# A change to a kernel

A Trainium2 kernel in raw Bass. Each change is traced through the code before it is run; then its result is given, and at the end why.

## The inputs

From the reference program:

~~~python
D_MODEL = 1024
BATCH = 1
SEQ = 256
DEPTH = 1
HEAD_DIM = 64
DILATED_GROUPS = ((128, 1), (512, 4), (2048, 16))
N_DIL = len(DILATED_GROUPS)
HEADS_PER_GROUP = 8
N_ATTN_HEADS = N_DIL * HEADS_PER_GROUP
ATTN_WIDTH = N_ATTN_HEADS * HEAD_DIM
ATTN_OUT_WIDTH = HEADS_PER_GROUP * HEAD_DIM
ATTN_BLOCK = 128
N_REL_BUCKETS = 32
REL_MAX_DISTANCE = 2048
D_INNER = 2 * D_MODEL
SSM_HEAD_DIM = 64
N_SSM_HEADS = D_INNER // SSM_HEAD_DIM
N_SSM_GROUPS = 4
HEADS_PER_SSM_GROUP = N_SSM_HEADS // N_SSM_GROUPS
D_STATE = 128
CONV_WIDTH = 4
SSD_CHUNK = 128
XBC_WIDTH = D_INNER + 2 * N_SSM_GROUPS * D_STATE
N_BRANCHES = 2
D_FF = -(-8 * D_MODEL // (3 * 256)) * 256
IN_PROJ_WIDTH = 3 * ATTN_WIDTH + D_INNER + XBC_WIDTH + N_SSM_HEADS + N_BRANCHES * D_MODEL
EPS = 1e-6
DEPTH_2 = 4
GRID_W = 64
CTX_LEN = 256
N_MIXERS = 3
D_FF_2 = 4 * D_MODEL
GLA_HEADS = 4
GLA_KEY_DIM = D_MODEL // 2
GLA_VAL_DIM = D_MODEL
GLA_DK = GLA_KEY_DIM // GLA_HEADS
GLA_DV = GLA_VAL_DIM // GLA_HEADS
def setup_inputs(seed=0):
    out = dict(first_inputs(seed))
    for name, value in second_inputs(seed + 1).items():
        if name != "x":
            out[name + "_2"] = value
    return out
def setup_inputs(seed=0):
    import zlib
    import numpy as np
    out = dict(_drawn_inputs(seed))
    spreads = {}
    factors = {'norm1_w': 2.782,
     'conv_b': 3.427,
     'ssm_norm_w': 4.72,
     'norm2_w': 3.795,
     'g_norm_mix_2': 5.091,
     'g_norm_mlp_2': 3.401,
     'gla_b_g_2': 4.261,
     'gla_g_head_2': 8.0,
     'conv_b_pw1_2': 43.289,
     'conv_b_dw_2': 37.326,
     'conv_ln_g_2': 43.538,
     'conv_ln_b_2': 178.795,
     'conv_b_pw2_2': 64.0,
     'attn_g_q_2': 28.379,
     'attn_g_k_2': 25.991,
     'd_skip': 2.9}
    for name, (base, spread) in spreads.items():
        noise = np.random.default_rng([zlib.crc32(name.encode()), seed]).standard_normal(out[name].shape)
        drawn = base * np.exp(spread * noise) if base else spread * noise
        out[name] = __import__('jax').numpy.asarray(drawn.astype(out[name].dtype))
    for name, factor in factors.items():
        out[name] = (out[name] * factor).astype(out[name].dtype)
    return out
~~~

## The kernel

This version passes the check below. Parts that the changes do not touch are left out, as marked.

~~~python
from contextlib import ExitStack
import numpy as np
import concourse.bass as bass
from concourse import mybir
F32 = mybir.dt.float32
F32R = mybir.dt.float32r
ALU = mybir.AluOpType
ACT = mybir.ActivationFunctionType
AX = mybir.AxisListType
P = 128
D = 1024
KC = D // P
S = 256
T2 = 2 * S
# ... lines 15 to 17 left out
RAW = 4
SPL = 2
MODU = 24
GAPM = 6
HD = 64
GROUP_HEADS = 8
DILATIONS = (1, 4, 16)
NG = len(DILATIONS)
BUCKETS = 32
# ... lines 27 to 29 left out
DI = 2 * D
SSM_HEADS = DI // HD
SSM_G = 4
NST = 128
XBC = DI + 2 * SSM_G * NST
FF = 2816
FC = FF // P
XC = XBC // P
LAYERS = 4
FF2 = 4 * D
GH = 4
DV = 256
GCH = 64
# ... lines 43 to 48 left out
    at, n = {}, 0
    for name, w in items:
        at[name] = (n, w)
        n += w
    return at, n
VEC, NVEC = layout([
# ... lines 55 to 59 left out
CST, NCST = layout([("ident", P), ("ones", P), ("tri", P), ("blocks", P), ("causal", GCH), ("anticausal", GCH),
# ... lines 61 to 88 left out
    rel = np.zeros((BUCKETS, 384 + NG * 384), np.float32)
# ... lines 90 to 107 left out
class Role:
    def __init__(self, eng, sems):
        self.eng, self.sems, self.n = eng, sems, {}
    def value(self, key):
        return self.n.get(key, 0)
    def next(self, name, k=1, key=None):
        key = key or "w " + name
        self.n[key] = self.n.get(key, 0) + k
        return self.sems[name], self.value(key)
    def made(self, name, k=1):
        self.n["m " + name] = self.n.get("m " + name, 0) + k
        return self.sems[name], k
    def answered(self, made, taken):
        return self.sems[taken], self.value("m " + made)
    def own(self, name):
        return self.sems[name], self.value("m " + name)
SEMS = (["raw_loaded%d" % i for i in range(RAW)] + [
    "first_loaded", "params_loaded", "tables_loaded", "x_loaded", "ctx_loaded", "first_summed", "rel_table", "rel_stored", "rel_loaded0", "rel_loaded1", "wg2_loaded",
    "rope_loaded", "result_ready", "stored",
# ... lines 127 to 133 stand in the diff
    "spread_ready", "gap_ready", "decay_ready", "spread_exp", "mix_ready", "y_ready", "y_taken",
    "zg_ready", "z_ready", "zlog_ready", "cum_ready", "expb_ready", "gaps_ready", "kd_exp", "kd_ready",
# ... lines 136 to 139 left out
def unit_plan():
    u = []
    def run(what, n):
        u.extend((what, k) for k in range(n))
# ... lines 144 to 153 stand in the diff
    for p, n in enumerate((8, 8, 6)):
        run(("ffn_in", p), n)
# ... lines 156 to 174 left out
    ring = []
# ... lines 176 to 190 left out
def mod_beside(what, k):
# ... lines 192 to 195 left out
    if isinstance(what, tuple) and isinstance(what[0], tuple) and what[0][1] < LAYERS - 1 and what[1] < 2:
        (kind, layer), p = what
        n = 8 * p + (4 if kind == "mlp_out" else 0) + k
# ... lines 199 to 204 stand in the diff
    split = [p for p, (what, k) in enumerate(ring) if not is_mod(what)]
    plain = [p for p, (what, k) in enumerate(ring) if is_mod(what)]
    at = {}
# ... lines 208 to 214 left out
def place(nc, ctx):
    b = Buffers()
    def sb(stack, name, shape, dt=F32):
        return stack.enter_context(nc.sbuf_tensor(name, shape, dt))
    b.vec = sb(ctx, "vec", [P, NVEC])
    b.cst = sb(ctx, "cst", [P, NCST])
    b.raw = [sb(ctx, f"raw{i}", [P, KC, UC]) for i in range(RAW)]
    b.whi = [sb(ctx, f"whi{i}", [P, KC, UC], F32R) for i in range(SPL)]
    b.wlo = [sb(ctx, f"wlo{i}", [P, KC, UC], F32R) for i in range(SPL)]
    b.x = sb(ctx, "x", [P, KC, T2])
    b.part = [sb(ctx, f"part{i}", [P, T2]) for i in range(4)]
    b.rstd = sb(ctx, "rstd", [P, T2])
    b.cond = sb(ctx, "cond", [P, KC, 32])
    b.modrow = sb(ctx, "modrow", [P, UC])
    b.mod = [sb(ctx, f"mod{i}", [P, 2 * MODC]) for i in range(2)]
    b.modg = [sb(ctx, f"modg{i}", [P, 2 * KC * 2]) for i in range(2)]
    b.sg = [sb(ctx, f"sg{i}", [P, T2]) for i in range(2)]
# ... lines 232 to 251 stand in the diff
            b.xdt = sb(st, "xdt", [P, 2, DI])
            b.dt = sb(st, "dt", [P, 8, 2, SSM_HEADS])
# ... lines 254 to 259 left out
            b.big = [sb(st, f"big{n}", [P, DI // P, S], F32R) for n in ("hi", "lo")]
            b.ssm_out = sb(st, "ssm_branch_out", [P, KC, S])
    b.xn = [sb(ctx, f"xn{n}", [P, KC, T2], F32R) for n in ("hi", "lo")]
    with ExitStack() as st:
        b.hid = [sb(st, f"hid{n}", [P, KC, T2], F32R) for n in ("hi", "lo")]
# ... lines 265 to 271 left out
        two = lambda name, shape: [[sb(st, f"{name}{i}{j}", shape) for j in range(2)] for i in range(2)]
# ... lines 273 to 282 left out
    with ExitStack() as st:
# ... lines 284 to 287 left out
        b.pt = [[sb(st, f"pt{i}{j}", [P, 4, P]) for j in range(2)] for i in range(2)]
# ... lines 289 to 294 stand in the diff
    return b.gqk[:, GH + h, :].rearrange("p (a t) -> p a t", t=P) if d else b.kdt0[h % 2][:]
# ... lines 296 to 300 left out
PAIR_STEPS = [(j, qt) for j in range(QH // 2) for qt in (0, 2, 1, 3)]
SCORE_BANKS, TURNED_BANKS, VALUE_BANKS = ((0, 1), (6, 7)), (4, 5), (2, 3)
def loads(nc, b, dram, R, sp):
# ... lines 304 to 306 left out
    sp.dma_start(b.cst[:, o:o + w], dram["cst"][:, o:o + w]).then_inc(R.sems["first_loaded"], 16)
    sp.dma_start(b.vec[:, 0:KC], dram["vec"][:, 0:KC]).then_inc(R.sems["first_loaded"], 16)
    wall, ring = dram["wall"], dram["ring"]
    split, plain, at = places(ring)
    for pos in range(len(ring)):
        if pos >= RAW:
            before = pos - RAW
            if is_mod(ring[before][0]):
                sp.wait_ge(R.sems["mod_rows"], plain.index(before) + 1)
            else:
                sp.wait_ge(R.sems["lo_ready"], split.index(before) + 1)
        sp.dma_start(b.raw[pos % RAW][:].rearrange("p k n -> p (k n)"), wall[pos]) \
            .then_inc(R.sems[f"raw_loaded{pos % RAW}"], 16)
        if pos == 1:
            sp.dma_start(b.vec[:, KC:NVEC], dram["vec"][:, KC:NVEC]).then_inc(R.sems["params_loaded"], 16)
            sp.dma_start(b.cst[:, 0:o], dram["cst"][:, 0:o]).then_inc(R.sems["params_loaded"], 16)
            sp.dma_start(b.cst[:, o + w:NCST], dram["cst"][:, o + w:NCST]).then_inc(R.sems["params_loaded"], 16)
# ... lines 324 to 329 stand in the diff
    sp.wait_ge(R.sems["stored"], 16)
def products(nc, b, R, pe, ring):
    mm = nc.tensor.matmul
    g = {"chunks": 0, "unit": 0, "norms": 0, "mods": 0}
    split, plain, at = places(ring)
    bank = b.bank
    cst = lambda name: b.cst[:, CST[name][0]:CST[name][0] + CST[name][1]]
    ident, ones, tri = cst("ident"), cst("ones"), cst("tri")
    def three(out, w, x, first, last):
        (wh, wl), (xh, xl) = w, x
        mm(out, wh, xh, start=first, stop=False)
        mm(out, wh, xl, start=False, stop=False)
        return mm(out, wl, xh, start=False, stop=last)
    def unit(x, t, kc=KC, k0=0, tokens_out=False, fresh=False, single=False,
# ... lines 344 to 346 left out
        for c in range(1 if single else 2):
# ... lines 348 to 357 left out
            else:
                tiles = t // P // 2
# ... lines 360 to 374 left out
            pe.wait_ge(R.sems["chunk_taken"], g["chunks"] - 1)
# ... lines 376 to 384 left out
    def mods(layer, n, bank_of_sums, first):
        for _ in range(n):
            m = g["mods"]
            pos = plain[m]
# ... lines 389 to 401 left out
    def mod_sums(m, layer, bank_of_sums, first):
        pe.wait_ge(R.sems["mod_rows_taken"], m + 1)
        for c in range(2):
            o = UC + 4 * (m - MODU * layer - first) + 2 * c
            last = mm(bank_of_sums[:, o:o + 2], b.modrow[:, c * P:(c + 1) * P], cst("strips"), start=True, stop=True)
        last.then_inc(*R.made("mod_ready"))
    def stage(n, x, t, fresh=False, beside=None, between=None, **kw):
        for k in range(n):
            what, number = ring[split[g["unit"]]]
            unit(x, t, fresh=fresh and k == 0, between=between and (lambda: between(k)), **kw)
            if beside:
# ... lines 413 to 421 stand in the diff
        g["norms"] += 1
# ... lines 423 to 425 left out
        mm(bank[4][:, 0:t], ones, b.part[(n - 1) % 2][:, 0:t], start=False, stop=True).then_inc(*R.made("sum_ready"))
# ... lines 427 to 432 left out
    stage(6, b.xn1, S, fresh=True)
# ... lines 434 to 436 left out
    for gr in range(NG):
        last = mm(bank[(4, 6, 7)[gr]][0:GROUP_HEADS, 0:384], b.relb[:, gr * GROUP_HEADS:(gr + 1) * GROUP_HEADS],
                  b.rel[:, 0:384], start=True, stop=True)
# ... lines 440 to 501 stand in the diff
        mm(bank[6][:, ct * 64:ct * 64 + 32], tri, b.dt[:, 2, ct, :], start=True, stop=True)
# ... lines 503 to 509 stand in the diff
    for gr in range(SSM_G):
# ... lines 511 to 513 left out
    pe.wait_ge(*R.next("state_taken", SSM_G))
    spread = [5, 6]
    def spread_sums(n):
        ct, quad = n // 8, n % 8
# ... lines 518 to 526 left out
    for ct in range(2):
# ... lines 528 to 535 stand in the diff
            n = ct * 8 + quad
            if quad < 7:
                spread_sums(n + 1)
            pe.wait_ge(*R.next("mix_ready"))
            if n >= 2:
                pe.wait_ge(*R.next("y_taken"))
            for h in range(4):
# ... lines 543 to 546 left out
                if ct:
                    last = mm(out, b.state1[:, head // 8, (head % 8) * HD:(head % 8 + 1) * HD],
# ... lines 549 to 555 stand in the diff
    stage(4, b.big, S, k0=KC, fresh=True)
    stage(8, b.xn1, S)
    stage(4, b.big, S, fresh=True)
    norm_sum(S)
    for p, n in enumerate((8, 8, 6)):
        stage(n, b.xn1, S, fresh=(p == 0))
        stage(4, b.big, S, kc=n, fresh=True)
# ... lines 563 to 587 left out
        def turn(h, c, tiles, out):
            for tt in tiles:
                last = nc.tensor.transpose(out[:, tt * P:(tt + 1) * P], b.go[:, tt, c * P:(c + 1) * P], ident)
            last.then_inc(*R.made("ot_ready"))
# ... lines 592 to 598 left out
        stage(1, b.xn, T2, fresh=True, single=True)
        pe.wait_ge(R.sems["chunk_taken"], 2 * at[("gla_qk", i // 3)])
        stage(4, b.xn, T2, beside=first_gates)
        stage(4, b.xn, T2, tokens_out=True, beside=first_weights)
        for _ in slow_unit(b.xn, t):
            pass
        pe.wait_ge(R.sems["chunk_taken"], 2 * at[("gla_r", i // 3)])
# ... lines 606 to 663 left out
        pe.wait_ge(R.sems["chunk_taken"], 2 * at[("gla_out", i // 3)])
        stage(4, b.xn, t, fresh=True)
    def conv():
        def depthwise(k):
            pe.wait_ge(R.sems["chunk_taken"], 2 * (at["pw1"] + k + 1))
# ... lines 669 to 689 left out
        stage(8, b.xn, T2, fresh=True, between=join_before, beside=depthwise_before)
# ... lines 691 to 697 left out
        stage(4, b.xn, T2, fresh=True)
# ... lines 699 to 730 left out
        def turn(n):
            tiles = 4 if PAIR_STEPS[n][1] < 2 else 2
            for odd in range(2):
                pe.wait_ge(*R.next("diag_ready"))
                if n:
                    pe.wait_ge(*R.next("turned_taken"))
                for i in range(tiles):
                    last = mm(bank[TURNED_BANKS[odd]][:, i * P:(i + 1) * P],
                              b.prob[n % 2][odd][:, i * P:(i + 1) * P], b.diag[n % 2][odd][:], start=True, stop=True)
                last.then_inc(*R.made("turned_ready"))
        def values(n):
            j, qt = PAIR_STEPS[n]
            tiles = range(4) if qt < 2 else range(2, 4)
            pe.wait_ge(R.sems["turned_taken"], turned_before + 2 * (n + 1))
            if n % 4 == 0 and j >= 2:
                pe.wait_ge(R.sems["part_lo"], parts_before + j - 1)
            for i, kt in enumerate(tiles):
                for odd in range(2):
                    base = HD * odd
                    last = mm(bank[VALUE_BANKS[j % 2]][base:base + HD, qt * P:(qt + 1) * P],
                              b.av[:, kt, (j // 2) * HD:(j // 2 + 1) * HD], b.pt[n % 2][odd][:, i, :],
                              start=(i == 0), stop=(i == len(tiles) - 1))
            last.then_inc(*R.made("values_ready"))
        stage(2, b.xn, T2, fresh=True, beside=heads_before)
        stage(1, b.xn, T2, tokens_out=True, beside=lambda k: heads_before(2))
        stage(4, b.xn, T2, beside=lambda k: heads_before(3 + k))
        pe.wait_ge(R.sems["chunk_taken"], 2 * at["att_out"])
# ... lines 758 to 775 left out
        stage(4, b.xn, T2, fresh=True)
# ... lines 777 to 797 left out
def splits_and_functions(nc, b, R, act, ring):
    fn = nc.scalar.activation
    g = {"unit": 0, "taken": 0, "part": 0}
    blocks, plain, at = places(ring)
    bank = b.bank
    def tables():
        nc.scalar.preload_act_table_set("natural_log_exp_and_others")
    def split():
        u = g["unit"]
        pos = blocks[u]
        act.wait_ge(R.sems[f"raw_loaded{pos % RAW}"], 16 * (pos // RAW + 1))
        if u >= SPL:
            act.wait_ge(*R.next("chunk_ready", 2, "hl_free"))
        nc.scalar.copy(b.whi[u % SPL][:], b.raw[pos % RAW][:]).then_inc(*R.made("hi_ready"))
        g["unit"] += 1
    def part(dst, src=None, width=None, by_chunk=None):
        if by_chunk is None:
            act.wait_ge(*R.next("part_ready"))
        else:
            act.wait_ge(R.sems["chunk_taken"], by_chunk)
        src = b.part[g["part"] % 4][:, 0:width] if src is None else src
        nc.scalar.copy(dst, src).then_inc(*R.made("part_hi"))
        g["part"] += 1
    def chunk():
        act.wait_ge(*R.next("chunk_ready", 1, "evac"))
    def room():
        act.wait_ge(R.sems["chunk_taken"], R.value("evac") + (-2))
    def stage(n, body=None, last=False):
        for k in range(n):
            if not (last and k == n - 1):
                split()
            if body is None:
                R.n["evac"] = R.n.get("evac", 0) + 2
            else:
                body(k)
            g["taken"] += 1
    def bank_of(c):
        return bank[2 * (g["taken"] % SPL) + c]
# ... lines 836 to 839 left out
    def squares(src, t, n=KC):
        act.wait_ge(*R.next("norm_input"))
        act.wait_ge(R.sems["part_lo"], R.value("m part_hi"))
        for c in range(n):
            square(c, src(c), t)
# ... lines 845 to 848 left out
                act.wait_ge(R.sems["chunk_taken"], R.value("evac"))
                square(2 * k + c, b.x[:, 2 * k + c, 0:t], t)
        return body
    def rstd(t, width):
# ... lines 853 to 865 left out
    act.wait_ge(R.sems["dve_step"], 1)
    act.wait_ge(R.sems["x_loaded"], 16)
    for c in range(KC):
        if c >= 4:
            act.wait_ge(*R.next("first_summed"))
        fn(b.part[c % 4][:, 0:S], b.x[:, c, 0:S], ACT.Square).then_inc(*R.made("square_ready"))
    rstd_of(S, D)
    split()
    for c in range(KC):
        part(b.xn1[0][:, c, :], width=S)
    act.wait_ge(R.sems["params_loaded"], 48)
# ... lines 877 to 898 stand in the diff
            n, w, bias = 2 * (k % 2) + c, VEC["conv_w"][0] + 4 * (2 * k + c) + 3, VEC["conv_b"][0] + 2 * k + c
            chunk()
# ... lines 901 to 918 left out
    fn(ab, ab, ACT.Exp, scale=-1.0).then_inc(*R.made("act_step"))
    act.wait_ge(*R.own("act_step"))
    fn(ab, ab, ACT.Ln, bias=1.0).then_inc(*R.made("dt_log"))
    act.wait_ge(*R.next("toend_in"))
    fn(b.dt[:, 6, 0, :], b.dt[:, 6, 0, :], ACT.Exp).then_inc(*R.made("toend_exp"))
    for n in range(16):
        act.wait_ge(*R.next("gap_ready"))
        fn(b.gap[n % 2][:], b.gap[n % 2][:], ACT.Exp).then_inc(*R.made("decay_ready"))
        if n >= 8:
            fn(b.part[n % 2][:], bank[5 + n % 2][:], ACT.Exp).then_inc(*R.made("spread_exp"))
    def gates(k):
        for c in range(2):
# ... lines 931 to 939 stand in the diff
    stage(8)
# ... lines 941 to 960 left out
    def operand_parts(i, which, t):
        for c in range(KC):
            act.wait_ge(*R.next("part_ready"))
            p = b.part[g["part"] % 4]
            for s in range(t // S):
                o, sc, sh = s * S, 2 * (which * KC + c) + s, 2 * (3 * which * KC + c) + s
                fn(p[:, o:o + S], p[:, o:o + S], ACT.Identity, scale=b.modg[i % 2][:, sc:sc + 1],
                   bias=b.mod[i % 2][:, sh:sh + 1]).then_inc(*R.made("act_step"))
# ... lines 969 to 1109 left out
                act.wait_ge(R.sems["chunk_taken"], R.value("evac"))
# ... lines 1111 to 1113 left out
        def exponent(n):
            nk = T2 if PAIR_STEPS[n][1] < 2 else S
            act.wait_ge(*R.next("neg_max"))
            for odd in range(2):
                col = 2 * (n % 2) + odd
                fn(b.prob[n % 2][odd][:, 0:nk], bank[SCORE_BANKS[n % 2][odd]][:, 0:nk], ACT.Exp,
                   bias=b.small[:, 20 + col:21 + col], scale=HD ** -0.5,
                   accum_out=b.small[:, 24 + col:25 + col]).then_inc(*R.made("exp_ready"))
# ... lines 1122 to 1167 left out
def halves_and_mixes(nc, b, R, pool, ring, dram):
    tt = nc.gpsimd.tensor_tensor
    g = {"part": 0}
    split, plain, at = places(ring)
    def part(hi, lo, src=None, width=None):
        pool.wait_ge(*R.next("part_hi"))
        src = b.part[g["part"] % 4][:, 0:width] if src is None else src
        tt(lo, src, hi, ALU.subtract).then_inc(*R.made("part_lo"))
        g["part"] += 1
# ... lines 1177 to 1188 left out
    def parts(n, pair, t):
# ... lines 1190 to 1192 left out
    parts(KC, b.xn1, S)
    pool.wait_ge(R.sems["rel_table"], 1)
# ... lines 1195 to 1209 stand in the diff
        last = tt(b.gap[n % 2][:], b.gap[n % 2][:], b.cbm[:, gr:gr + 1, :].to_broadcast([P, 4, P]), ALU.mult)
        if ct:
# ... lines 1212 to 1218 stand in the diff
        for c in range(4 * gr, 4 * gr + 4):
            part(b.big[0][:, c, 0:S], b.big[1][:, c, 0:S], width=S)
# ... lines 1221 to 1231 left out
            pool.wait_ge(R.sems["chunk_taken"], 2 * at[("gla_g1", i // 3)])
# ... lines 1233 to 1251 left out
            pool.wait_ge(R.sems["chunk_taken"], 2 * at["att_k"] + 2)
# ... lines 1253 to 1258 left out
def vectors(nc, b, R, dve, ring):
    ttn, sct, stt, cp = nc.vector.tensor_tensor, nc.vector.tensor_scalar, nc.vector.scalar_tensor_tensor, \
        nc.vector.tensor_copy
    g = {"unit": 0, "taken": 0, "part": 0, "rows": 0}
    blocks, plain, at = places(ring)
    bank = b.bank
    def vec(name, c=0, w=1):
        o = VEC[name][0]
        if isinstance(c, int):
            return b.vec[:, o + c:o + c + w]
        return b.vec[:, bass.ds(c + o, w)]
    def cst(name):
        return b.cst[:, CST[name][0]:CST[name][0] + CST[name][1]]
    def at_chunk(buf, c):
        if isinstance(c, int):
            return buf[:, c, :]
        return buf[:, bass.ds(c, 1), :].rearrange("p a t -> p (a t)")
    def step(ins):
        ins.then_inc(*R.made("dve_step"))
        dve.wait_ge(*R.own("dve_step"))
    def split():
        u = g["unit"]
        dve.wait_ge(*R.next("hi_ready"))
        ttn(b.wlo[u % SPL][:], b.raw[blocks[u] % RAW][:], b.whi[u % SPL][:], ALU.subtract).then_inc(*R.made("lo_ready"))
        g["unit"] += 1
    def part(width):
        if g["part"] >= 4:
            dve.wait_ge(*R.next("part_lo"))
        g["part"] += 1
        return b.part[(g["part"] - 1) % 4][:, 0:width]
# ... lines 1289 to 1291 left out
    def chunk():
        dve.wait_ge(*R.next("chunk_ready"))
    def bank_of(c):
        return bank[2 * (g["taken"] % SPL) + c]
    def stage(n, body, last=False):
        for k in range(n):
            if not (last and k == n - 1):
                split()
            what, number = ring[blocks[g["taken"]]]
            body(k)
            g["taken"] += 1
# ... lines 1303 to 1311 stand in the diff
        if m:
            dve.wait_ge(R.sems["mod_ready"], m)
        cp(b.modrow[:], bank_of_rows[:, 0:UC]).then_inc(*R.made("mod_rows_taken"))
        g["rows"] += 1
    def take_mods(layer, k, n, sums):
        dve.wait_ge(R.sems["mod_ready"], MODU * layer + k + n)
        m = b.mod[layer % 2][:].rearrange("p (m s) -> p m s", s=2)
        ttn(m[:, 2 * k:2 * (k + n), :], sums[:, UC + 4 * k:UC + 4 * (k + n)].rearrange("p (m s) -> p m s", s=2),
            vec("b_mod", layer * MODC + 2 * k, 2 * n).unsqueeze(2).to_broadcast([P, 2 * n, 2]), ALU.add) \
            .then_inc(*R.made("mod_taken"))
        if k + n == MODU:
            dve.wait_ge(*R.own("mod_taken"))
            for which, name in enumerate(("g_mix", "g_mlp")):
                sc = m[:, (1 + 3 * which) * KC:(2 + 3 * which) * KC, :]
                stt(b.modg[layer % 2][:].rearrange("p (n c s) -> p n c s", n=2, s=2)[:, which, :, :], sc, 1.0,
                    vec(name, layer * KC, KC).unsqueeze(2).to_broadcast([P, KC, 2]), ALU.add, ALU.mult) \
                    .then_inc(*R.made("dve_step"))
            dve.wait_ge(*R.own("dve_step"))
# ... lines 1330 to 1366 left out
    stage(6, take_to(b.qk, S, reverse=True))
    dve.wait_ge(*R.next("rel_rows"))
    for gr in range(NG):
        last = ttn(b.reltab[:, gr, :], bank[(4, 6, 7)[gr]][0:GROUP_HEADS, 0:384],
                   b.rel[0:GROUP_HEADS, 384 * (gr + 1):384 * (gr + 2)], ALU.add)
    last.then_inc(*R.made("rel_table"))
    stage(6, take_to(b.qk, S, off=12))
    def take_v(k):
        for c in range(2):
            chunk()
            dst = b.v[:, c, k * UC:(k + 1) * UC] if isinstance(k, int) else b.v[:, c, bass.ds(k * UC, UC)]
# ... lines 1378 to 1425 stand in the diff
    def conv4(k):
        for tap in range(3):
            for c in range(2):
                n, ch = 2 * (k % 2) + c, 2 * k + c
# ... lines 1430 to 1432 left out
                elif tap == 1:
                    dve.wait_ge(R.sems["chunk_taken"], R.value("m chunk_taken") + (c - 1))
                else:
                    dve.wait_ge(R.sems["dve_step"], R.value("m dve_step") + (c - 1))
                ins = stt(b.cacc[n][:], b.cin[n][:, tap:tap + S], vec("conv_w", ch * 4 + tap), b.cacc[n][:],
                          ALU.mult, ALU.add)
                ins.then_inc(*R.made(("chunk_taken", "dve_step", "conv_ready")[tap]))
        if k:
            conv_out(k - 1)
# ... lines 1442 to 1449 stand in the diff
        for c in range(2):
# ... lines 1451 to 1454 left out
    dve.wait_ge(*R.own("chunk_taken"))
    lin, ab = b.dt[:, 0, :, :], b.dt[:, 1, :, :]
    stt(ab, lin, -1.0, lin, ALU.mult, ALU.max).then_inc(*R.made("dt_abs"))
    dve.wait_ge(*R.next("dt_log"))
    step(stt(b.dt[:, 3, :, :], lin, 0.0, ab, ALU.max, ALU.add))
    for ct in range(2):
        last = stt(b.dt[:, 2, ct, :], b.dt[:, 3, ct, :], -1.0, b.dt[:, 7, 0, :], ALU.mult, ALU.mult)
    last.then_inc(*R.made("dta_ready"))
    for ct in range(2):
        for gr in range(SSM_G):
# ... lines 1465 to 1471 left out
        last = cp(b.dt[:, 4 + s, :, :], bank[6][:, 0:128].rearrange("p (c s h) -> p s c h", c=2, s=2)[:, s, :, :])
# ... lines 1473 to 1478 left out
    for gr in range(SSM_G):
# ... lines 1480 to 1489 left out
    def gap(n):
        ct, quad = n // 8, n % 8
# ... lines 1492 to 1499 left out
    for n in range(16):
        if n < 15 and n != 7:
            gap(n + 1)
        ct, quad = n // 8, n % 8
# ... lines 1504 to 1530 stand in the diff
            chunk()
            o = b.ssm_out[:, 2 * (k % 4) + c, :]
            if k < 4:
                cp(o, bank_of(c)[:, 0:S]).then_inc(*R.made("chunk_taken"))
            else:
                ttn(o, bank_of(c)[:, 0:S], o, ALU.add).then_inc(*R.made("chunk_taken"))
    stage(8, take_ssm)
    dve.wait_ge(*R.own("chunk_taken"))
    def take_gates(k):
        for c in range(2):
            R.n["w chunk_ready"] += 1
            dve.wait_ge(*R.next("gate_ready"))
            ch = 2 * (k % 4) + c
# ... lines 1544 to 1578 left out
        for _ in range(2 if ahead else 0):
# ... lines 1580 to 1853 left out
        def pair(j):
            dve.wait_ge(*R.next("values_ready", 4))
            cp(part(T2), bank[VALUE_BANKS[j % 2]][:]).then_inc(*R.made("part_ready"))
# ... lines 1857 to 1897 left out
    ring = unit_plan()
    reltab = nc.dram_tensor("relative_offsets", [GROUP_HEADS, NG, 384], F32, kind="Internal").ap()
# ... lines 1900 to 1903 left out
        sems = {n: ctx.enter_context(nc.semaphore(n)) for n in SEMS}
# ... lines 1905 to 1940 left out
    vec = np.concatenate([cols[n] for n in VEC], axis=1)
# ... lines 1942 to 1952 left out
    ffn_in, ffn_out = a["w_ffn_in"][0], a["w_ffn_out"][0]
# ... lines 1954 to 2023 left out
    relb = np.ascontiguousarray(a["rel_bias"])
    tokens = np.concatenate([a["x"][0], a["ctx_2"][0]])
    x = np.ascontiguousarray(tokens.T.reshape(KC, P, T2).transpose(1, 0, 2))
    cst, rel, rope = constants()
# ... lines 2028 to 2040 left out
~~~

## The check

Each version is built for the chip and then run in the instruction-level simulator with its race detector on. The run must end, and the outputs must be finite and agree with the reference within bounds. A version can fail by a data race, a semaphore race, a deadlock, NaN or inf, wrong values, a read of memory that it has not written, or a refusal by the build. The simulator fills memory that was never written with NaN and refuses most reads of bytes that still belong to an earlier tile.

## Change 1, to the kernel above

~~~diff
--- before.py
+++ after.py
@@ -127,7 +127,7 @@
     "cond_ready", "mod_ready", "mod_taken", "mod_rows", "mod_rows_taken", "hi_ready", "lo_ready", "chunk_ready", "chunk_taken", "part_ready", "part_hi", "part_lo",
     "dve_step", "act_step", "norm_input", "square_ready", "square_summed", "sum_ready", "stat_read", "rstd_ready",
     "gate_ready", "rel_rows", "cin_ready", "conv_ready", "xbc_ready",
-    "scores_ready", "logits_taken", "neg_max", "exp_ready", "recip_ready", "probs_ready", "turned_ready",
+    "scores_ready", "fill_taken", "z_sig", "z_gated", "logits_taken", "neg_max", "exp_ready", "recip_ready", "probs_ready", "turned_ready",
     "turned_taken", "values_ready",
     "dt_abs", "dt_log", "dta_ready", "sums_ready", "xs_turned", "xs_taken", "b_turned", "b_taken",
     "toend_in", "toend_exp", "toend_ready", "state_ready", "state_taken", "cb_ready", "cb_taken",
@@ -144,10 +144,10 @@
     run("q", 6)
     run("k", 6)
     run("v", 6)
+    run("z", 8)
     run("attn_branch", 4)
     run("xbc", 12)
     run("dt", 1)
-    run("z", 8)
     run("ssm", 8)
     run("gates", 8)
     run("out", 4)
@@ -199,6 +199,10 @@
         if n < MODU - 2 * GAPM:
             return layer + 1, 2 * GAPM + n
     return None
+def mod_first(layer, m):
+    return 2 * GAPM if layer else 18 if m >= 18 else 0
+def mod_last(layer, m):
+    return m == MODU - 1 or (layer == 0 and m == 17)
 def is_mod(what):
     return isinstance(what, tuple) and what[0] == "mod"
 def places(ring):
@@ -232,20 +236,22 @@
     b.small = sb(ctx, "small", [P, 64])
     with ExitStack() as one:
         b.xn1 = [sb(one, f"xn1{n}", [P, KC, S], F32R) for n in ("hi", "lo")]
-        b.attn_out = sb(one, "attn_branch_out", [P, KC, S])
+        b.z = sb(one, "z", [P, DI // P, S])
         with ExitStack() as st:
-            b.ao = [sb(st, f"ao{n}", [P, 4, S], F32R) for n in ("hi", "lo")]
             b.qk = sb(st, "qk", [P, 2 * AW // P, S])
             b.v = sb(st, "v", [P, 2, AW])
-            b.rel = sb(st, "rel", [BUCKETS, 384 * (1 + NG)])
-            b.relb = sb(st, "relb", [BUCKETS, NG * GROUP_HEADS])
-            b.reltab = sb(st, "reltab", [GROUP_HEADS, NG, 384])
-            b.bias = [sb(st, f"bias{i}", [P, NG, S]) for i in range(2)]
-            b.logits = [sb(st, f"logits{i}", [P, NG, S]) for i in range(2)]
-            b.turned = [sb(st, f"turned{i}", [P, 6, P]) for i in range(2)]
-        b.y = sb(one, "y", [P, DI // P, S])
+            b.ao = [sb(st, f"ao{n}", [P, 4, S], F32R) for n in ("hi", "lo")]
+            b.bias = [sb(st, "bias", [P, 2 * NG, S])[:], b.x[:, 0:2 * NG, S:T2]]
+            with ExitStack() as tables:
+                b.rel = sb(tables, "rel", [BUCKETS, 384 * (1 + NG)])
+                b.relb = sb(tables, "relb", [BUCKETS, NG * GROUP_HEADS])
+                b.reltab = sb(tables, "reltab", [GROUP_HEADS, NG, 384])
+            b.logits = [sb(st, f"logits{i}", [P, 2, NG, S]) for i in range(2)]
+            b.turned = sb(st, "turned", [P, 4 * NG, P])
+        b.attn_out = sb(one, "attn_branch_out", [P, KC, S])
+        b.xs = sb(one, "xs", [P, DI // P, S])
         with ExitStack() as st:
-            b.xbc = sb(st, "xbc", [P, XC, S])
+            b.bc = sb(st, "bc", [P, 2 * SSM_G, S])
             with ExitStack() as cv:
                 b.cin = [sb(cv, f"cin{i}", [P, S + 4]) for i in range(4)]
                 b.cacc = [sb(cv, f"cacc{i}", [P, S]) for i in range(4)]
@@ -289,6 +295,16 @@
         b.diag = [[sb(st, f"diag{i}{j}", [P, P]) for j in range(2)] for i in range(2)]
     b.bank = [ctx.enter_context(nc.psum_tensor(f"bank{i}", [P, 512], F32)) for i in range(8)]
     return b
+PAIRS = [(j, qt) for j in range(GROUP_HEADS // 2) for qt in range(2)]
+PIECES = ((0, 2, 7, 0), (1, 0, 6, 0), (0, 0, 4, 0), (1, 1, 6, S), (0, 1, 4, S), (1, 2, 7, S))
+def turned_groups(qt):
+    tiles = [(odd, gr, kt) for odd in range(2) for gr in range(NG) for kt in range(qt + 1)]
+    return [tiles[n:n + 4] for n in range(0, len(tiles), 4)]
+def diagonal_of(b, n, odd):
+    o = P * (2 * (n % 2) + odd)
+    return b.sg[0][:, o:o + P]
+def xbc_column(b, c):
+    return b.xs[:, c, :] if c < DI // P else b.bc[:, c - DI // P, :]
 def gated_queries(b, h, d):
     return b.gqk[:, h, :] if d else b.qb0[h % 2][:]
 def turned_keys(b, h, d):
@@ -324,6 +340,8 @@
         if pos == RAW - 1:
             sp.dma_start(b.rel[:], dram["rel"]).then_inc(R.sems["tables_loaded"], 16)
             sp.dma_start(b.relb[:], dram["relb"]).then_inc(R.sems["tables_loaded"], 16)
+        if ring[pos] == (("ffn_in", 0), 0):
+            sp.wait_ge(R.sems["logits_taken"], len(PAIRS))
             sp.dma_start(b.x[:, :, S:T2], dram["x"][:, :, S:T2]).then_inc(R.sems["ctx_loaded"], 16)
     sp.wait_ge(*R.next("result_ready"))
     sp.dma_start(dram["out"], b.x[:, :, 0:S]).then_inc(R.sems["stored"], 16)
@@ -413,9 +431,9 @@
                 beside(k)
             mod = mod_beside(what, number)
             if mod:
-                mods(mod[0], 1, bank[5], 2 * GAPM if mod[0] else 0)
-                if mod[1] == MODU - 1:
-                    mod_sums(MODU * (mod[0] + 1) - 1, mod[0], bank[5], 0)
+                mods(mod[0], 1, bank[5], mod_first(*mod))
+                if mod_last(*mod):
+                    mod_sums(MODU * mod[0] + mod[1], mod[0], bank[5], 0)
     def norm_sum(t, n=KC):
         if g["norms"]:
             pe.wait_ge(*R.next("stat_read"))
@@ -440,62 +458,91 @@
     last.then_inc(*R.made("rel_rows"))
     stage(6, b.xn1, S)
     stage(6, b.xn1, S, tokens_out=True)
-    pe.wait_ge(R.sems["chunk_taken"], 2 * at["attn_branch"])
-    steps = [(h, qt) for h in range(GROUP_HEADS) for qt in range(2)]
+    pe.wait_ge(R.sems["chunk_taken"], 2 * at["z"])
+    pe.wait_ge(R.sems["mod_taken"], 1)
+    def beside():
+        for k in range(8):
+            s = g["unit"] % SPL
+            pe.wait_ge(*R.next("lo_ready"))
+            for c in range(2):
+                if k:
+                    pe.wait_ge(R.sems["fill_taken"], 2 * k + c - 1)
+                for r in range(KC):
+                    last = three(bank[2 + c][:, 0:S], [w[s][:, r, c * P:(c + 1) * P] for w in (b.whi, b.wlo)],
+                                 [h[:, r, 0:S] for h in b.xn1], r == 0, r == KC - 1)
+                    if r == KC - 1:
+                        last.then_inc(*R.made("chunk_ready"))
+                        g["chunks"] += 1
+                        R.next("chunk_taken")
+                    if r % 2:
+                        yield
+            g["unit"] += 1
+    def go_on(parts, n):
+        for _ in range(n):
+            next(parts, None)
     def scores(n):
-        h, qt = steps[n]
+        j, qt = PAIRS[n]
         nk = P * (qt + 1)
-        base = HD * (h % 2)
-        if n >= 2:
+        if n:
             pe.wait_ge(*R.next("logits_taken"))
-        for gr in range(NG):
-            c = gr * 4 + h // 2
-            out = bank[4][:, gr * P:(gr + 1) * P] if qt == 0 else \
-                bank[6 + gr // 2][:, (gr % 2) * S:(gr % 2) * S + nk]
-            last = mm(out, b.qk[base:base + HD, c, qt * P:(qt + 1) * P],
+        for odd, gr, o, col in PIECES:
+            c, base = gr * 4 + j, HD * odd
+            last = mm(bank[o][:, col:col + nk], b.qk[base:base + HD, c, qt * P:(qt + 1) * P],
                       b.qk[base:base + HD, 12 + c, 0:nk], start=True, stop=True)
-        last.then_inc(*R.made("scores_ready"))
-    before = R.n["w part_lo"]
+            if (odd, gr) in ((0, 1), (1, 2)):
+                last.then_inc(*R.made("scores_ready"))
     def values(n):
-        h, qt = steps[n]
-        kt = qt + 1
-        if n >= 8 and n % 4 == 0:
-            pe.wait_ge(R.sems["part_lo"], before + h // 2 - 1)
-        base = HD * (h % 2)
-        for i in range(NG * kt):
-            col = (i // kt) * GROUP_HEADS * HD + h * HD
-            last = mm(bank[2 + (h // 2) % 2][base:base + HD, qt * P:(qt + 1) * P],
-                      b.v[:, i % kt, col:col + HD], b.turned[n % 2][:, i, :], start=(i == 0),
-                      stop=(i == NG * kt - 1))
-        last.then_inc(*R.made("values_ready"))
+        j, qt = PAIRS[n]
+        pe.wait_ge(R.sems["turned_taken"], sum(len(turned_groups(q)) for _, q in PAIRS[:n + 1]))
+        if qt == 0 and j:
+            pe.wait_ge(R.sems["part_ready"], KC + j)
+        tiles = [(gr, kt) for gr in range(NG) for kt in range(qt + 1)]
+        for i, (gr, kt) in enumerate(tiles):
+            for odd in range(2):
+                base, col = HD * odd, (gr * GROUP_HEADS + 2 * j + odd) * HD
+                last = mm(bank[5][base:base + HD, qt * P:(qt + 1) * P], b.v[:, kt, col:col + HD],
+                          b.turned[:, odd * len(tiles) + i, :], start=(i == 0), stop=(i == len(tiles) - 1))
+                if i == len(tiles) - 1:
+                    last.then_inc(*R.made("values_ready"))
+    def turn(n):
+        j, qt = PAIRS[n]
+        for group in turned_groups(qt):
+            m = R.value("m turned_ready")
+            if m >= 2:
+                pe.wait_ge(R.sems["turned_taken"], m - 1)
+            for i, (odd, gr, kt) in enumerate(group):
+                pe.wait_ge(R.sems["diag_ready"], 2 * n + odd + 1)
+                last = mm(bank[m % 2][:, i * P:(i + 1) * P], b.logits[n % 2][:, odd, gr, kt * P:(kt + 1) * P],
+                          diagonal_of(b, n, odd), start=True, stop=True)
+            last.then_inc(*R.made("turned_ready"))
+    parts = beside()
     scores(0)
-    for n, (h, qt) in enumerate(steps):
-        if n + 1 < len(steps):
+    go_on(parts, 6)
+    for n in range(len(PAIRS)):
+        if n + 1 < len(PAIRS):
             scores(n + 1)
-        kt = qt + 1
-        pe.wait_ge(*R.next("probs_ready"))
-        if n:
-            pe.wait_ge(*R.next("turned_taken"))
-        for i in range(NG * kt):
-            last = nc.tensor.transpose(bank[i // 4][:, (i % 4) * P:(i % 4 + 1) * P],
-                                       b.logits[n % 2][:, i // kt, (i % kt) * P:(i % kt + 1) * P], ident)
-        last.then_inc(*R.made("turned_ready"))
+        go_on(parts, 3)
         if n:
             values(n - 1)
-    pe.wait_ge(*R.next("turned_taken"))
-    values(len(steps) - 1)
+        go_on(parts, 2)
+        turn(n)
+        go_on(parts, 2)
+    go_on(parts, 8 * KC)
+    values(len(PAIRS) - 1)
+    R.next("turned_taken", R.value("m turned_ready"))
+    R.next("diag_ready", 2 * len(PAIRS))
     stage(4, b.ao, S, kc=4, fresh=True)
     stage(12, b.xn1, S)
     stage(1, b.xn1, S, tokens_out=True)
     for ct in range(2):
         for gr in range(SSM_G):
             if gr == 0 and ct == 0:
-                pe.wait_ge(R.sems["chunk_taken"], 2 * at["z"])
+                pe.wait_ge(R.sems["chunk_taken"], 2 * at["ssm"])
             if ct * SSM_G + gr >= 2:
                 pe.wait_ge(*R.next("xs_taken"))
             for c in range(4):
                 last = nc.tensor.transpose(bank[4 + gr % 2][:, c * P:(c + 1) * P],
-                                           b.xbc[:, gr * 4 + c, ct * P:(ct + 1) * P], ident)
+                                           b.xs[:, gr * 4 + c, ct * P:(ct + 1) * P], ident)
             last.then_inc(*R.made("xs_turned"))
     pe.wait_ge(*R.next("dta_ready"))
     for ct in range(2):
@@ -503,7 +550,7 @@
         last = mm(bank[6][:, ct * 64 + 32:ct * 64 + 64], ones, b.dt[:, 2, ct, :], start=True, stop=True)
     last.then_inc(*R.made("sums_ready"))
     for gr in range(SSM_G):
-        last = nc.tensor.transpose(bank[7][:, gr * P:(gr + 1) * P], b.xbc[:, 16 + gr, 0:P], ident)
+        last = nc.tensor.transpose(bank[7][:, gr * P:(gr + 1) * P], b.bc[:, gr, 0:P], ident)
     last.then_inc(*R.made("b_turned"))
     pe.wait_ge(*R.next("xs_taken", 2))
     pe.wait_ge(*R.next("b_taken"))
@@ -528,8 +575,8 @@
         if ct:
             pe.wait_ge(*R.next("cb_taken"))
         for gr in range(SSM_G):
-            last = mm(bank[4][:, gr * P:(gr + 1) * P], b.xbc[:, 16 + gr, ct * P:(ct + 1) * P],
-                      b.xbc[:, 20 + gr, ct * P:(ct + 1) * P], start=True, stop=True)
+            last = mm(bank[4][:, gr * P:(gr + 1) * P], b.bc[:, gr, ct * P:(ct + 1) * P],
+                      b.bc[:, SSM_G + gr, ct * P:(ct + 1) * P], start=True, stop=True)
         last.then_inc(*R.made("cb_ready"))
         spread_sums(ct * 8)
         for quad in range(8):
@@ -549,7 +596,6 @@
                               b.part[2 + n % 2][:, h * P:(h + 1) * P], start=False, stop=True)
             last.then_inc(*R.made("y_ready"))
     pe.wait_ge(*R.next("y_taken", 2))
-    stage(8, b.xn1, S)
     for gr in range(SSM_G):
         norm_sum(S, n=4)
     stage(4, b.big, S, fresh=True)
@@ -877,22 +923,38 @@
     cv = VEC["c"][0]
     fn(b.small[:, 0:16], b.vec[:, cv:cv + 16], ACT.Sigmoid).then_inc(*R.made("gate_ready"))
     stage(18)
-    def exponent(n):
+    def z_column(c):
+        chunk()
+        nc.scalar.copy(b.z[:, 2 * (g["taken"] - at["z"]) + c, :], bank[2 + c][:, 0:S]).then_inc(*R.made("fill_taken"))
+    tables()
+    for n, (j, qt) in enumerate(PAIRS):
+        nk = P * (qt + 1)
         act.wait_ge(*R.next("neg_max"))
-        nk = P * (n % 2 + 1)
-        fn(b.logits[n % 2][:, :, 0:nk], b.logits[n % 2][:, :, 0:nk], ACT.Exp, bias=b.small[:, 20 + n % 2:21 + n % 2],
-           accum_out=b.small[:, 24 + n % 2:25 + n % 2]).then_inc(*R.made("exp_ready"))
-    for n in range(2 * GROUP_HEADS):
-        exponent(n)
+        for odd in range(2):
+            col = 2 * (n % 2) + odd
+            L = b.logits[n % 2][:, odd, :, 0:nk]
+            fn(L, L, ACT.Exp, bias=b.small[:, 20 + col:21 + col], accum_out=b.small[:, 24 + col:25 + col]) \
+                .then_inc(*R.made("exp_ready"))
+        z_column(0)
         act.wait_ge(*R.next("recip_ready"))
-        nk = P * (n % 2 + 1)
-        fn(b.logits[n % 2][:, :, 0:nk], b.logits[n % 2][:, :, 0:nk], ACT.Copy,
-           scale=b.small[:, 28 + n % 2:29 + n % 2]).then_inc(*R.made("probs_ready"))
-        if n % 4 == 1 and n > 1:
-            part(b.ao[0][:, n // 4 - 1, :], width=S)
+        o = CST["ident"][0]
+        for odd in range(2):
+            col = 28 + 2 * (n % 2) + odd
+            fn(diagonal_of(b, n, odd), b.cst[:, o:o + P], ACT.Copy, scale=b.small[:, col:col + 1]) \
+                .then_inc(*R.made("diag_ready"))
+        z_column(1)
+        split()
+        g["taken"] += 1
+        if n >= 3 and n % 2:
+            part(b.ao[0][:, n // 2 - 1, :], width=S)
     part(b.ao[0][:, 3, :], width=S)
     stage(4)
     def conv_in(k):
+        if k < 8:
+            if k >= 4:
+                act.wait_ge(*R.next("z_gated"))
+            fn(b.part[k % 4][:].rearrange("p (a t) -> p a t", t=S), b.z[:, 2 * k:2 * k + 2, :], ACT.Sigmoid) \
+                .then_inc(*R.made("z_sig"))
         if k >= 2:
             act.wait_ge(*R.next("xbc_ready", 2))
         for c in range(2):
@@ -931,9 +993,8 @@
             chunk()
             room()
             fn(b.sg[c][:, 0:S], bank_of(c)[:, 0:S], ACT.Sigmoid).then_inc(*R.made("gate_ready"))
-    stage(8, gates)
     for gr in range(SSM_G):
-        squares(lambda c: b.y[:, 4 * gr + c, :], S, 4)
+        squares(lambda c: b.xs[:, 4 * gr + c, :], S, 4)
         rstd(S, DI // SSM_G)
         for c in range(4):
             part(b.big[0][:, 4 * gr + c, :], width=S)
@@ -1195,15 +1256,15 @@
     tab = dram["reltab"]
     pool.dma_start(tab, b.reltab[:]).then_inc(R.sems["rel_stored"], 16)
     pool.wait_ge(R.sems["rel_stored"], 16)
-    for h in range(GROUP_HEADS):
-        if h >= 2:
-            pool.wait_ge(R.sems["logits_taken"], 2 * (h - 1))
-        window = bass.AP(tensor=tab.tensor, offset=tab.offset + h * NG * 384, ap=[[1, P], [384, NG], [1, S]])
-        pool.dma_start(b.bias[h % 2][:], window).then_inc(R.sems[f"rel_loaded{h % 2}"], 16)
-        if h in (4, 6, 7):
-            c = {4: 0, 6: 1, 7: 2}[h]
-            part(b.ao[0][:, c, 0:S], b.ao[1][:, c, 0:S], width=S)
-    part(b.ao[0][:, 3, 0:S], b.ao[1][:, 3, 0:S], width=S)
+    for j in range(GROUP_HEADS // 2):
+        if j >= 2:
+            pool.wait_ge(R.sems["logits_taken"], 2 * (j - 1))
+        window = bass.AP(tensor=tab.tensor, offset=tab.offset + 2 * j * NG * 384, ap=[[1, P], [384, 2 * NG], [1, S]])
+        pool.dma_start(b.bias[j % 2], window).then_inc(R.sems[f"rel_loaded{j % 2}"], 16)
+        if j == 3:
+            part(b.ao[0][:, 0, 0:S], b.ao[1][:, 0, 0:S], width=S)
+    for c in range(1, 4):
+        part(b.ao[0][:, c, 0:S], b.ao[1][:, c, 0:S], width=S)
     for n in range(16):
         ct, gr = n // 8, n % 8 // 2
         pool.wait_ge(*R.next("decay_ready"))
@@ -1212,7 +1273,7 @@
             pool.wait_ge(*R.next("spread_exp"))
             last = tt(b.part[2 + n % 2][:].rearrange("p (h t) -> p h t", h=4),
                       b.part[n % 2][:].rearrange("p (h t) -> p h t", h=4),
-                      b.xbc[:, 20 + gr:21 + gr, P:2 * P].to_broadcast([P, 4, P]), ALU.mult)
+                      b.bc[:, SSM_G + gr:SSM_G + gr + 1, P:2 * P].to_broadcast([P, 4, P]), ALU.mult)
         last.then_inc(*R.made("mix_ready"))
     for gr in range(SSM_G):
         sum_squares(S, 4)
@@ -1303,9 +1364,9 @@
             beside = mod_beside(what, number)
             if beside:
                 take_rows(bank[5])
-                if beside[1] == MODU - 1:
-                    m = 2 * GAPM if beside[0] else 0
-                    take_mods(beside[0], m, MODU - m, bank[5])
+                if mod_last(*beside):
+                    m = mod_first(*beside)
+                    take_mods(beside[0], m, beside[1] + 1 - m, bank[5])
     def take_rows(bank_of_rows):
         m = g["rows"]
         dve.wait_ge(R.sems["mod_rows"], m + 1)
@@ -1378,48 +1439,55 @@
             cp(dst, bank_of(c)[:, 0:UC]).then_inc(*R.made("chunk_taken"))
     stage(6, take_v)
     def front(n):
-        h, qt = n // 2, n % 2
-        nk = P * (qt + 1)
-        L = b.logits[n % 2]
-        dve.wait_ge(*R.next("scores_ready"))
+        j, qt = PAIRS[n]
+        nk, o, col = P * (qt + 1), P - P * qt, 2 * (n % 2)
+        L, bias = b.logits[n % 2], b.bias[j % 2].rearrange("p (o g) k -> p o g k", o=2)
+        dve.wait_ge(*R.next("scores_ready", 2))
         if qt == 0:
-            dve.wait_ge(*R.next(f"rel_loaded{h % 2}", 16))
-        o = P - P * qt
-        if qt == 0:
-            stt(L[:, :, 0:nk], bank[4][:, 0:NG * P].rearrange("p (g k) -> p g k", g=NG), HD ** -0.5,
-                b.bias[h % 2][:, :, o:o + nk], ALU.mult, ALU.add).then_inc(*R.made("logits_taken"))
-        else:
-            stt(L[:, 0:2, :], bank[6][:].rearrange("p (g k) -> p g k", g=2), HD ** -0.5,
-                b.bias[h % 2][:, 0:2, o:o + nk], ALU.mult, ALU.add).then_inc(*R.made("dve_step"))
-            stt(L[:, 2, :], bank[7][:, 0:nk], HD ** -0.5, b.bias[h % 2][:, 2, o:o + nk],
-                ALU.mult, ALU.add).then_inc(*R.made("logits_taken"))
-            dve.wait_ge(*R.own("dve_step"))
+            dve.wait_ge(*R.next(f"rel_loaded{j % 2}", 16))
+        for odd in range(2):
+            stt(L[:, odd, 0:2, 0:nk], bank[4 + 2 * odd][:].rearrange("p (g k) -> p g k", g=2)[:, :, 0:nk], HD ** -0.5,
+                bias[:, odd, 0:2, o:o + nk], ALU.mult, ALU.add).then_inc(*R.made("dve_step"))
+        stt(L[:, :, 2, 0:nk], bank[7][:].rearrange("p (o k) -> p o k", o=2)[:, :, 0:nk], HD ** -0.5,
+            bias[:, :, 2, o:o + nk], ALU.mult, ALU.add).then_inc(*R.made("logits_taken"))
+        dve.wait_ge(*R.own("dve_step"))
         dve.wait_ge(*R.own("logits_taken"))
-        step(nc.vector.tensor_reduce(b.small[:, 16 + n % 2:17 + n % 2], L[:, :, 0:nk], AX.XY, ALU.max))
-        sct(b.small[:, 20 + n % 2:21 + n % 2], b.small[:, 16 + n % 2:17 + n % 2], -1.0, None, ALU.mult) \
+        for odd in range(2):
+            nc.vector.tensor_reduce(b.small[:, 16 + col + odd:17 + col + odd], L[:, odd, :, 0:nk], AX.XY, ALU.max) \
+                .then_inc(*R.made("dve_step"))
+        dve.wait_ge(*R.own("dve_step"))
+        sct(b.small[:, 20 + col:22 + col], b.small[:, 16 + col:18 + col], -1.0, None, ALU.mult) \
             .then_inc(*R.made("neg_max"))
     def pair(c):
-        dve.wait_ge(*R.next("values_ready", 4))
+        dve.wait_ge(R.sems["values_ready"], 4 * (c + 1))
         cp(part(S).rearrange("p (a t) -> p a t", t=P),
-           bank[2 + c % 2][:, 0:S].rearrange("p (a t) -> p a t", t=P)[:, :, ::-1]).then_inc(*R.made("part_ready"))
+           bank[5][:, 0:S].rearrange("p (a t) -> p a t", t=P)[:, :, ::-1]).then_inc(*R.made("part_ready"))
     front(0)
-    for n in range(16):
-        kt = n % 2 + 1
-        dve.wait_ge(*R.next("exp_ready"))
-        nc.vector.reciprocal(b.small[:, 28 + n % 2:29 + n % 2], b.small[:, 24 + n % 2:25 + n % 2]) \
+    for n, (j, qt) in enumerate(PAIRS):
+        col = 2 * (n % 2)
+        dve.wait_ge(*R.next("exp_ready", 2))
+        nc.vector.reciprocal(b.small[:, 28 + col:30 + col], b.small[:, 24 + col:26 + col]) \
             .then_inc(*R.made("recip_ready"))
-        if n < 15:
+        if n + 1 < len(PAIRS):
             front(n + 1)
-        dve.wait_ge(*R.next("turned_ready"))
-        n0 = min(4, NG * kt)
-        turned = b.turned[n % 2]
-        last = cp(turned[:, 0:n0, :], bank[0][:, 0:n0 * P].rearrange("p (a t) -> p a t", t=P))
-        if kt == 2:
-            last = cp(turned[:, 4:6, :], bank[1][:, 0:2 * P].rearrange("p (a t) -> p a t", t=P))
-        last.then_inc(*R.made("turned_taken"))
-        if n % 4 == 0 and n:
-            pair(n // 4 - 1)
-    pair(3)
+        if n:
+            dve.wait_ge(R.sems["values_ready"], 2 * n)
+        at_tile = 0
+        for group in turned_groups(qt):
+            m = R.value("w turned_ready")
+            dve.wait_ge(*R.next("turned_ready"))
+            cp(b.turned[:, at_tile:at_tile + len(group), :],
+               bank[m % 2][:, 0:len(group) * P].rearrange("p (a t) -> p a t", t=P)).then_inc(*R.made("turned_taken"))
+            at_tile += len(group)
+        if n >= 2 and qt == 0:
+            pair(j - 1)
+        split()
+        g["taken"] += 1
+    pair(GROUP_HEADS // 2 - 1)
+    R.next("values_ready", 2 * len(PAIRS))
+    R.n["w chunk_ready"] += 16
+    dve.wait_ge(R.sems["fill_taken"], 16)
+    cp(b.small[:, 62:63], b.small[:, 63:64]).then_inc(*R.made("chunk_taken", 16))
     stage(4, take_to(b.attn_out, S))
     for c in range(4):
         step(nc.vector.memset(b.cin[c][:, 0:3], 0.0))
@@ -1442,8 +1510,12 @@
     def conv_out(k):
         for c in range(2):
             dve.wait_ge(*R.next("gate_ready"))
-            ttn(at_chunk(b.xbc, k * 2 + c), b.cacc[2 * (k % 2) + c][:], b.sg[c][:, (k % 2) * S:(k % 2 + 1) * S],
+            ttn(xbc_column(b, k * 2 + c), b.cacc[2 * (k % 2) + c][:], b.sg[c][:, (k % 2) * S:(k % 2 + 1) * S],
                 ALU.mult).then_inc(*R.made("xbc_ready"))
+        if k < 8:
+            dve.wait_ge(*R.next("z_sig"))
+            z = b.z[:, 2 * k:2 * k + 2, :]
+            ttn(z, z, b.part[k % 4][:].rearrange("p (a t) -> p a t", t=S), ALU.mult).then_inc(*R.made("z_gated"))
     stage(12, conv4)
     conv_out(11)
     def take_dt(k):
@@ -1504,27 +1576,22 @@
         dve.wait_ge(*R.next("y_ready"))
         for c in range(2):
             ch = quad * 2 + c
-            last = stt(b.y[:, ch, ct * P:(ct + 1) * P], b.xbc[:, ch, ct * P:(ct + 1) * P], vec("dskip", ch),
-                       bank[n % 2][:, c * P:(c + 1) * P], ALU.mult, ALU.add)
+            y = b.xs[:, ch, ct * P:(ct + 1) * P]
+            last = stt(y, y, vec("dskip", ch), bank[n % 2][:, c * P:(c + 1) * P], ALU.mult, ALU.add)
         last.then_inc(*R.made("y_taken"))
+        dve.wait_ge(*R.own("y_taken"))
+        y = b.xs[:, 2 * quad:2 * quad + 2, ct * P:(ct + 1) * P]
+        ttn(y, y, b.z[:, 2 * quad:2 * quad + 2, ct * P:(ct + 1) * P], ALU.mult).then_inc(*R.made("dve_step"))
         if n == 7:
             cb()
             gap(8)
-    dve.wait_ge(*R.own("y_taken"))
-    def take_z(k):
-        for c in range(2):
-            chunk()
-            dve.wait_ge(*R.next("gate_ready"))
-            y = at_chunk(b.y, k * 2 + c)
-            step(ttn(y, y, b.sg[c][:, 0:S], ALU.mult))
-            ttn(y, bank_of(c)[:, 0:S], y, ALU.mult).then_inc(*R.made("chunk_taken"))
-    stage(8, take_z)
+    dve.wait_ge(*R.own("dve_step"))
     for gr in range(SSM_G):
         x_ready()
         dve.wait_ge(*R.next("rstd_ready"))
         for c in range(4):
             ch = 4 * gr + c
-            stt(part(S), b.y[:, ch, :], vec("ssm_norm", ch), b.rstd[:, 0:S], ALU.mult, ALU.mult) \
+            stt(part(S), b.xs[:, ch, :], vec("ssm_norm", ch), b.rstd[:, 0:S], ALU.mult, ALU.mult) \
                 .then_inc(*R.made("part_ready"))
     def take_ssm(k):
         for c in range(2):
~~~

### Trace

1. The hunks in order.
 - SEMS gains `fill_taken`, `z_sig`, `z_gated`.
 - The plan moves `z` (8 units) between `v` and `attn_branch`.
 - `mod_first`/`mod_last` cut layer 0's mods at 17/18.
 - `place` adds `z`, `xs`, `bc`, lays `logits`/`turned` over `rel`/`relb`/`reltab`, and puts `bias[1]` in `b.x[:, 0:6, S:T2]`.
 - Helpers: `PAIRS`, `PIECES`, `turned_groups`, `diagonal_of` (in `sg[0]`), `xbc_column`.
 - SP delays the ctx load until `("ffn_in", 0)`.
 - PE rewrites attention as 8 head-pair steps on banks 4, 6, 7 (scores), 0, 1 (turns), 5 (values), with z products on banks 2, 3 from the generator `beside()`.
 - ACT takes z columns, builds diagonals and splits once per step; `conv_in` adds a sigmoid of z into `part`.
 - Pool loads bias per pair.
 - DVE rewrites `front`, `pair` and the loop, gates z in `conv_out`, and multiplies y by z in place in `xs`; `take_z` goes.

2. Overlay: does `logits` destroy `rel` or `reltab` too early? `front(0)` waits `rel_loaded0`, and Pool issues that window only after `pool.wait_ge(R.sems["rel_stored"], 16)`, which itself follows `rel_table`. PE and DVE reads of `rel` precede `rel_table`. The sizes are 6144+96+4608 bytes below 18432 bytes, and every byte of `logits` read was written by `front`. This is ordered.

3. `bias[1]` in `b.x`: the ctx DMA waits `logits_taken` of 8, the last `front`, and VectorE's queue is strict FIFO according to the Trainium skill's PSUM page. Window shape [128, 6, 256] matches, and head order (2j+odd)*3+gr matches the `(o g)` split.

4. Scores: the six pieces put odd=0 in bank 4, odd=1 in bank 6, and both in bank 7, first and last. Could two row tiles meet in bank 7? Piece 0 (rows 0-63) and piece 5 (rows 64-127) have pieces 1 to 4 between them, and matmuls complete in program order; piece 5 follows piece 3 on its own rows, which ends after piece 0. The next `scores` waits `logits_taken`.

5. Turns: qt=0 gives 6 tiles, groups 4+2; qt=1 gives 12, groups 4+4+4. PE waits `m - 1` before reusing bank `m % 2`, and DVE's `m` is the same count. `turned` is rewritten only after `values_ready` 2n, that is `values(n - 1)`. Counts agree: 4*2+4*3 = 20.

6. Split counts, since `beside()` now contains `pe.wait_ge(*R.next("lo_ready"))`. ACT has one `split()` before the norm parts plus `stage(18)`: 19 splits, u = 0..18. PE has consumed 18 units (6+6+6), so z unit 0 waits `lo_ready` 19 and z unit 1 waits 20. Who makes number 20? On ACT, u=19 is split at the end of loop trip n=0, after both `z_column` calls. On DVE, the matching `split()` stands at the end of its trip n=0.

7. Now count the generator's steps. `if r % 2: yield` gives 4 yields per column, 8 per unit. The ninth `next` therefore finishes unit 0's bookkeeping, enters k=1, and emits the wait for `lo_ready` 20 before its matmuls. PE's program order is `scores(0)`, `go_on(parts, 6)` (steps 1-6), then trip n=0: `scores(1)`, `go_on(parts, 3)` (steps 7, 8, 9), no `values`, `go_on(parts, 2)` (10, 11), `turn(0)`. Thus the wait for `lo_ready` 20 stands before `turn(0)` in PE's queue.

8. Can DVE give `lo_ready` 20 before `turn(0)`? Trip n=0 on DVE runs `exp_ready`, the reciprocal, `front(1)`, and then, for the first group, `dve.wait_ge(*R.next("turned_ready"))`; `split()` follows it after both groups. `turned_ready` number 1 is incremented only by the last matmul of `turn(0)`'s first group. So PE waits for DVE's split, and DVE waits for PE's turn: a cycle.

9. Could an unseen earlier DVE split supply it? DVE's opening lines are left out, but a twentieth split needs `hi_ready` 20, which ACT makes only after `neg_max` of step 0, hence after `front(0)`. Any twentieth split placed ahead of `front(0)` would block DVE before it makes `neg_max`, and the code from `front(0)` to the loop has no split. `lo_ready` is incremented in `split()` alone. `logits_taken` for `scores(1)` comes from `front(0)`, so PE does reach the ninth step.

10. Does only the first trip suffer? Before `turn(n)` PE has run 11+7n steps; unit n+1 begins at step 8n+9. 11+7n >= 8n+9 holds for n = 0, 1, 2, so three trips carry the same cycle; from n=3 on, unit n+1 begins after `turn(n)`. The opposite shortage, ACT's `z_column(0)` needing 8n+4 steps before diagonal n, closes at n=7 with 60 against 60.

11. Remaining places. `values` reuses bank 5 after `part_ready` KC+j. z's banks close with `fill_taken` 2k+c-1. The carrier `cp(b.small[:, 62:63], b.small[:, 63:64])` reads column 63, whose first writer is in left-out lines, so nothing is claimed. In-place y in `xs` follows the PE transposes of both ct; `2 * at["ssm"]` = 86 equals 36+16+8+24+2.

12. Weighing: the dataflow largely closes, but the cycle of steps 7 and 8 is met in the first attention trip and depends on no timing. PE is expected to stop at `lo_ready` 20, DVE at `turned_ready` 1, and ACT soon after, so the run should hang before any output. Column 63 of `small` is a lesser unknown and comes later.

Verdict before the run: it deadlocks (chance of passing: 4 in 100).

### Result

The version failed with a data race.

~~~text
PsumBankConflict: PSUM bank conflict (core 0): PE WRITE(bank7) and the earlier PE WRITE(bank7) both use PSUM bank 7, partitions 0-31, and nothing orders them: the earlier instruction is PE instruction #1056 and engine PE is only synchronized with PE instructions through #1055. PSUM collision: two Tensor Engine matmuls from different row tiles (stationary operands at SBUF partitions 0 and 64, tiling mode 64x128) write the same PSUM bank quadrant (partitions 0-127 and 0-127) without ordering. The PE array runs different row tiles of one tiling mode concurrently; on trn2 this is NRT error 1004 (PSUM_COLLISION) at 4 or more fp32 columns per matmul and silently wrong sums at 1-2 columns.
Prior Instruction I-1983 :  PE Matmult wait:S[mod_taken]>=1 out=[dt.float32@bank7_set:[[512, 128], [1, 128]]] in=[dt.float32@qk_set+5120:[[6144, 64], [1, 128]], dt.float32@qk_set+2048:[[6144, 64], [1, 128]]] start_tensor_calc=True stop_tensor_calc=True tile_size=(64, 128) tile_position=(0, 0) 
Current Instruction I-1988 :  PE Matmult out=[dt.float32@bank7_set+256:[[512, 128], [1, 128]]] in=[dt.float32@qk_set+398336:[[6144, 64], [1, 128]], dt.float32@qk_set+395264:[[6144, 64], [1, 128]]] start_tensor_calc=True stop_tensor_calc=True tile_size=(64, 128) tile_position=(64, 0)  update:S[scores_ready]++1
~~~

## Trying a fix

Step 4 missed this. `PIECES` puts heads on rows 0-63 and 64-127 into bank 7. I-1983, the prior line and #1056, is piece 0 of `scores(0)`; I-1988, the current line, is piece 5, the (1, 2) entry at +256. PE is synchronized only through #1055, and queue order does not order row tiles. Piece 5 needs a wait on a row-0 completion: piece 4 already makes `scores_ready` 2n+1, behind piece 0. Banks 4 and 6 each hold one head, and `values` and `turn` contract over all 128 rows, so they need nothing. Steps 6-10 hold a second fault: `turn(n)` needs at least 8n+4 generator steps and at most 8n+8 before it, against 11+7n. Pacing 4, then 2, 2 and 4 gives 8n+8.

~~~diff
--- before.py
+++ after.py
@@ -488,4 +488,6 @@
         for odd, gr, o, col in PIECES:
             c, base = gr * 4 + j, HD * odd
+            if (odd, gr) == (1, 2):
+                pe.wait_ge(*R.own("scores_ready"))
             last = mm(bank[o][:, col:col + nk], b.qk[base:base + HD, c, qt * P:(qt + 1) * P],
                       b.qk[base:base + HD, 12 + c, 0:nk], start=True, stop=True)
@@ -518,14 +520,14 @@
     parts = beside()
     scores(0)
-    go_on(parts, 6)
+    go_on(parts, 4)
     for n in range(len(PAIRS)):
         if n + 1 < len(PAIRS):
             scores(n + 1)
-        go_on(parts, 3)
+        go_on(parts, 2)
         if n:
             values(n - 1)
         go_on(parts, 2)
         turn(n)
-        go_on(parts, 2)
+        go_on(parts, 4)
     go_on(parts, 8 * KC)
     values(len(PAIRS) - 1)
~~~

The wait covers pieces 0 to 4 and cannot block, since piece 4 needs nothing later. Unit n+1 now starts after `turn(n)`, so `lo_ready` n+20 has a maker, and the first column of unit n still precedes diagonal n. The generator gets 68 calls in the loop for 64 yields, which `next(parts, None)` allows. Left over are column 63 of `small`, mods beside z and later semaphore counts in lines not printed. Passing is somewhat likelier than not. Chance of passing: 64 in 100.

The patched version passed the check.

The run confirms that the conflict is gone and the run ends with agreeing values, in the simulator, not on a chip. The patch cures the fault. Waiting on piece 4 orders more than piece 0 needs and gives up the overlap of pieces 4 and 5. Eight generator steps instead of eleven now precede `turn(0)`. The pacing was never run alone, so the cycle stays proven by recount only. The try misplaced its 68 calls: 4 come before the loop and 64 inside it. The 65th ends the generator, so `go_on(parts, 8 * KC)` now does nothing.

## Why change 1 failed

The deciding rule is in the message and in the Trainium skill's PSUM page: different row tiles may not access one bank at the same time, and software must order them, even at disjoint columns. Before the change one `scores(n)` used one `base`, and a bank's next head waited for `logits_taken`.

The second fault's rule: an engine may not wait for a semaphore whose maker waits for something later in that engine's own queue.

Harm on a chip is unclear: the four matmuls between the two writes may keep them apart.

The trace in hindsight. Step 4 went wrong. It asked the right question, then closed it with "matmuls complete in program order; piece 5 follows piece 3 on its own rows, which ends after piece 0". Completion order was taken as synchronisation across row tiles. The PSUM page excludes this case, and the printed `PIECES`, `base` and absence of a wait showed it.

Step 12's ranking falls too: the conflict is inside `scores(0)`, before the ninth generator step.

The cycle of steps 6 to 10 holds on recount, but no run reached it, as the conflict stopped the simulation first. The patched version lacks it: `turn(n)` stands after step 8n+8 and before step 8n+9. It also kept the read of column 63 of `small`, the unknown of steps 11 and 12, and passed.

To carry over. When a change interleaves matmuls whose stationary and moving operands start in different row tiles, here at partitions 0 and 64, list each PSUM bank with the row tiles that write it. Between writes from two different row tiles of one tiling mode to one bank quadrant, require an explicit drain or a semaphore wait that covers the earlier write, even at disjoint columns and with other matmuls between.
